# A change to a kernel

A Trainium2 kernel in Tile. Each change is traced through the code before it is run; then its result is given, and at the end why.

## The inputs

From the reference program:

~~~python
D_MODEL = 1024
BATCH = 1
SEQ = 1024
DEPTH = 1
HEAD_DIM = 64
ATTN_HEADS = 8
RWKV_HEADS = 8
ATTN_WIDTH = ATTN_HEADS * HEAD_DIM
RWKV_WIDTH = RWKV_HEADS * HEAD_DIM
MIX_WIDTH = ATTN_WIDTH + RWKV_WIDTH
DECAY_LORA = 64
ICLR_LORA = 64
GATE_LORA = 128
RWKV_COLS = 3 * RWKV_WIDTH + DECAY_LORA + ICLR_LORA + GATE_LORA
IN_COLS = 3 * ATTN_WIDTH + RWKV_COLS
DILATED_PATTERNS = ((128, 1), (512, 4), (2048, 16))
ATTN_BLOCK = 128
D_FF = -(-8 * D_MODEL // (3 * 256)) * 256
NORM_EPS = 1e-6
LNX_EPS = 64e-5
kernel_name = 'hymba_dilated_attn_rwkv7_swiglu'
_first_inputs = setup_inputs
_narrow_inputs = setup_inputs
~~~

The reference program's inputs, by name, type and shape:

~~~text
x: float32 [1, 1024, 1024]
norm1_g: float32 [1, 1024]
w_in: float32 [1, 1024, 3328]
q_norm_g: float32 [1, 64]
k_norm_g: float32 [1, 64]
attn_out_g: float32 [1, 512]
rwkv_mu: float32 [1, 1792]
w0: float32 [1, 512]
w2: float32 [1, 64, 512]
a0: float32 [1, 512]
a2: float32 [1, 64, 512]
g2: float32 [1, 128, 512]
k_k: float32 [1, 512]
k_a: float32 [1, 512]
r_k: float32 [1, 8, 64]
lnx_g: float32 [1, 512]
lnx_b: float32 [1, 512]
w_out: float32 [1, 1024, 1024]
norm2_g: float32 [1, 1024]
w_gate: float32 [1, 1024, 2816]
w_up: float32 [1, 1024, 2816]
w_down: float32 [1, 2816, 1024]
~~~

## The kernel

This version passes the check below. Parts that the changes do not touch are left out, as marked.

~~~python
import math
from contextlib import ExitStack
import concourse.bass as bass
import concourse.tile as tile
from concourse import mybir
from concourse._compat import with_exitstack
F32 = mybir.dt.float32
F32R = mybir.dt.float32r
AF = mybir.ActivationFunctionType
ALU = mybir.AluOpType
AX = mybir.AxisListType
PSUM = bass.MemoryType.PSUM
DRAM = bass.MemoryType.DRAM
S = 1024
D = 1024
KT = 8
DFF = 2816
NFF = DFF // 128
HB = 512
LC = 64
NC8 = HB // LC
NW = 7
NSB = 8
NRAW = 5
NVAL = 3
NPT = 4
GLAT = 5
HOLD = {"DVE": 200}
PASSES = 2
LATER = 1
GPOOL = 3
NFIRST = 3
NWARM = 18
NLAST = 2
NA = 2
NOPS = 5
NFRAW = 6
KAPPA = -0.5 * math.exp(-0.5)
V_MU, V_W0, V_A0, V_KK, V_KA, V_RK, V_QG, V_KG, NV = 0, 14, 18, 22, 26, 30, 34, 35, 36
C_ID, C_MASK, C_SCAN, C_MERGE, C_UINIT, C_PERM, NCST = 0, 128, 256, 768, 800, 928, 1060
NFIX = C_MASK
LAG = {"PE": 200, "ACT": 145, "DVE": 140, "POOL": 65, "SP": 900}
OWN = {"PE": 0, "ACT": 100, "DVE": 130, "POOL": 95, "SP": 900}
def bc(ap, shape):
    return ap.broadcast_to(shape)
class Op:
    def __init__(self, eng, name, fn, a, k):
        self.eng, self.name, self.fn, self.a, self.k = eng, name, fn, a, k
class Lane:
    def __init__(self, kind, eng):
        self.kind, self.eng = kind, eng
    def __getattr__(self, name):
        fn = getattr(self.eng, name)
        return lambda *a, **k: Op(self.kind, name, fn, a, k)
class Wait:
    def __init__(self, *marks):
        self.marks = marks
class Mark:
    def __init__(self, mark):
        self.mark = mark
class Get:
    def __init__(self, kind="bank", n=None):
        self.kind, self.n = kind, n
class Free:
    def __init__(self, tag, kind="bank"):
        self.tag, self.kind = tag, kind
class Stream:
    def __init__(self, gen, rank):
        self.gen, self.rank, self.head, self.t, self.done, self.gift = gen, rank, None, 0.0, False, None
class Flow:
    def __init__(self):
        self.now, self.clk, self.marks, self.streams = 0.0, {}, {}, []
        self.slots, self.keys, self.count, self.shared = {}, {}, {}, set()
        self.free, self.weights = {}, 0.0
    def tile(self, pool, shape, dtype, name, tag=None, bufs=1):
        tag = tag or name
        t = pool.tile(shape, dtype, name=name, tag=tag, bufs=bufs)
        n = self.count.get((id(pool), tag), 0)
        self.count[id(pool), tag] = n + 1
        self.keys[t.tensor.name] = id(pool), tag, n % bufs
        return t
    def add(self, rank, gen):
        s = Stream(gen, rank)
        s.t = self.now
        self.streams.append(s)
        self.streams.sort(key=lambda s: s.rank)
        return s
    def scan(self, op):
        def size(ap):
            n = 1
            for d in ap.shape[1:]:
                n *= d
            return n
        args = [("out" if i == 0 else "in", v) for i, v in enumerate(op.a)] + list(op.k.items())
        aps = [(k, v) for k, v in args if hasattr(v, "tensor")]
        op.wr = [self.keys[v.tensor.name] for k, v in aps if k in ("out", "accum_out") and v.tensor.name in self.keys]
        op.rd = [self.keys[v.tensor.name] for k, v in aps if k not in ("out", "accum_out") and v.tensor.name in self.keys]
        op.wr += [k for k in op.rd if k[0] in self.shared]
        n = max(size(v) for k, v in aps)
# ... lines 100 to 117 left out
    def advance(self, s):
        while s.head is None and not s.done:
            gift, s.gift = s.gift, None
            try:
                s.head = s.gen.send(gift)
            except StopIteration:
                s.done = True
            if isinstance(s.head, Mark):
                self.marks[s.head.mark] = s.t
                s.head = None
            elif isinstance(s.head, Free):
                self.free[s.head.kind][s.head.tag] = s.t
                s.head = None
            elif isinstance(s.head, Op):
                self.scan(s.head)
    def ready(self, s):
        op = s.head
        if isinstance(op, Wait):
            if any(m not in self.marks for m in op.marks):
                return None
            return max((self.marks[m] for m in op.marks), default=0.0)
        if isinstance(op, Get):
            t, n = sorted(self.free[op.kind].values()), op.n or 1
            return t[n - 1] if len(t) >= n else None
        r = self.clk.get(op.eng, 0.0)
        if op.eng == "SP":
            r = max(r, self.clk.get("queues", 0.0) - 3000)
        for keys, which in ((op.rd, 0), (op.wr, 0), (op.wr, 1)):
            for k in keys:
                if k in self.slots:
                    for e, t in self.slots[k][which].items():
                        if e != op.eng or (e == "SP" and (keys is op.rd or which)):
                            r = max(r, t + LAG[e] + (60 if op.eng == "PE" else 0))
                        elif keys is op.rd and which == 0:
                            r = max(r, t + OWN[e])
        return r
    def issue(self, s, r):
# ... lines 155 to 158 left out
        if isinstance(op, Get):
            free = self.free[op.kind]
            s.gift = sorted(free, key=free.get)[:op.n or 1]
            for tag in s.gift:
                del free[tag]
# ... lines 164 to 181 left out
    def emit(self, op):
        op.fn(*op.a, **op.k)
    def run(self, until):
        while True:
            best = None
            for s in self.streams:
                self.advance(s)
            held = {}
            for s in self.streams:
# ... lines 191 to 195 left out
                if isinstance(s.head, Op):
                    eng = s.head.eng
                    if eng in held and max(r, self.now) + s.head.cost > held[eng]:
                        continue
                    if eng in HOLD and s.rank == 3.1 and self.now < r <= self.now + HOLD[eng]:
                        held[eng] = min(r, held.get(eng, r))
                if best is None or r < best[0]:
                    best = r, s
                    if r <= self.now:
                        break
            self.streams = [s for s in self.streams if not s.done]
            if all(s.done for s in until):
                return
# ... lines 209 to 212 left out
def hymba_kernel(ctx: ExitStack, tc: tile.TileContext, x, w_in, w2a2, g2, w_out, w_gate, w_up,
# ... lines 214 to 217 left out
    ACT, DVE, POOL = Lane("ACT", nc.scalar), Lane("DVE", nc.vector), Lane("POOL", nc.gpsimd)
    PE, SP = Lane("PE", nc.tensor), Lane("SP", nc.sync)
    T = flow.tile
    const = ctx.enter_context(tc.tile_pool(name="const", bufs=1))
    psum = ctx.enter_context(tc.tile_pool(name="psum", bufs=1, space=PSUM))
    dram = ctx.enter_context(tc.tile_pool(name="dram", bufs=1, space=DRAM))
    flow.shared.add(id(psum))
    flow.free["bank"] = {f"bank{i}": 0.0 for i in range(4)}
    def bank(tag):
        return T(psum, [128, 512], F32, tag)
    cs = const.tile([128, NFIX], F32, name="cs")
    vc = const.tile([128, NV], F32, name="vc")
    ident = cs[:, C_ID:C_ID + 128]
    nhalf = const.tile([128, 16], F32, name="nhalf")
    omm = const.tile([128, 14], F32, name="omm")
    w0h = const.tile([128, 8], F32, name="w0h")
    kah = const.tile([128, 8], F32, name="kah")
    def col(i):
        return vc[:, i:i + 1]
    q_d = [dram.tile([512, S], F32, name=f"q{p}_d") for p in "hl"]
    k_d = [dram.tile([512, S], F32, name=f"k{p}_d") for p in "hl"]
    rkv_d = dram.tile([1536, S], F32, name="rkv_d")
    v_d = dram.tile([S, 1024], F32, name="v_d")
    mix_d = dram.tile([S, 512], F32, name="mix_d")
    h_d = dram.tile([DFF, S], F32, name="h_d")
    def pow_rsqrt(o, i):
        return POOL.tensor_tensor(out=o, in0=i, in1=nhalf[:, 0:o.shape[1]], op=ALU.pow)
    def split(src, hi, lo, eng=DVE):
        yield ACT.activation(hi, src, AF.Copy)
        yield eng.tensor_tensor(out=lo, in0=src, in1=hi.bitcast(F32), op=ALU.subtract)
    def passes(hi_a, lo_a, hi_b, lo_b):
        return ((hi_a, hi_b), (hi_a, lo_b), (lo_a, hi_b))
    def transposes(ps, src, n=4):
        for j in range(n):
            yield PE.transpose(out=ps[:, j * 128:(j + 1) * 128], in_=src[:, j * 128:(j + 1) * 128], identity=ident)
    def transpose_split(src, hi, lo, gain=None):
        for g in range(2):
            if gain:
                yield from gain(g)
            tag = yield Get()
            ps = bank(tag)
            yield from transposes(ps, src[:, 512 * g:512 * g + 512])
            n = 4 // len(hi[g])
            for j, (h, l) in enumerate(zip(hi[g], lo[g])):
                yield from split(ps[:, 128 * n * j:128 * n * j + 128 * n].rearrange("p (k t) -> p k t", k=n), h, l)
            yield Free(tag)
    def mm3(out, a, b, asl, bsl, ks=range(KT)):
        n, last = 0, 3 * len(ks) - 1
        for x_, y_ in passes(*a, *b):
            for k in ks:
                yield PE.matmul(out=out, lhsT=x_[:, k, asl], rhs=y_[:, k, bsl], start=(n == 0), stop=(n == last))
                n += 1
    def row_rsqrt(rs, ss, xt, sq):
        yield ACT.activation(sq, xt, AF.Square, accum_out=ss)
        yield POOL.tensor_scalar(out=ss, in0=ss, scalar1=1.0 / D, scalar2=1e-6, op0=ALU.mult, op1=ALU.add)
        yield pow_rsqrt(rs, ss)
    def norm_T(pool, xt, xn, gbc, hi, lo, e):
        rs = T(pool, [128, 1], F32, f"nrs{e}")
        yield from row_rsqrt(rs, T(pool, [128, 1], F32, f"nss{e}"), xt, xn)
        yield DVE.scalar_tensor_tensor(out=xn, in0=xt, scalar=rs[:, 0:1], in1=gbc, op0=ALU.mult, op1=ALU.mult)
        yield from transpose_split(xn, hi, lo)
    px = tc.tile_pool(name="px", bufs=1)
    PX = px.__enter__()
    p1 = tc.tile_pool(name="p1", bufs=1)
    P1 = p1.__enter__()
    def inputs(h, q, n):
        if h:
            return [T(P1, [128, 4, HB], F32R, f"xn1{q}{n}")]
        if q == 0:
            return [T(PX, [128, 4, HB], F32R, f"xn0{n}", tag="x0", bufs=2)]
        return [T(PX, [128, 2, HB], F32R, f"xn1{n}{j}", tag="x1", bufs=4) for j in range(2)]
    xin = [[[inputs(h, q, n) for n in "hl"] for q in range(2)] for h in range(2)]
    tc.swap_default_side()
    pr = tc.tile_pool(name="pr", bufs=1)
    PR = pr.__enter__()
    tc.swap_default_side()
    pw = tc.tile_pool(name="pw", bufs=1)
    PW = pw.__enter__()
    rc = PR.tile([128, C_UINIT - NFIX], F32, name="rc")
    smask = rc[:, 0:128]
    mmask = rc[:, C_MERGE - NFIX:C_MERGE - NFIX + 32]
    w2a2s = PR.tile([128, 512], F32, name="w2a2s")
    g2s = PR.tile([128, 512], F32, name="g2s")
# ... lines 301 to 308 left out
    nrs = PR.tile([128, 8], F32, name="nrs")
# ... lines 310 to 328 left out
    def settle():
        yield Wait("x")
        yield SP.dma_start(rc, cst[:, NFIX:C_UINIT])
        yield SP.dma_start(w2a2s, w2a2)
        yield SP.dma_start(g2s, g2)
        yield Mark("constants")
    def warm():
        z = T(PR, [128, HB], mybir.dt.bfloat16, "z", tag="kbT", bufs=2)
        yield POOL.memset(z, 0.0)
        ps = bank("mm1")
        for i in range(NWARM):
            yield PE.matmul(out=ps, lhsT=z[:, 0:128], rhs=z, start=(i == 0), stop=(i == NWARM - 1))
    def spread():
        ones = T(PR, [1, 128], F32, "ones", tag="Sp", bufs=2)
        yield POOL.memset(ones, 1.0)
        yield Wait("grow")
        for g in range(2):
            yield PE.matmul(out=gains[g], lhsT=ones, rhs=xts["grow"][:, 512 * g:512 * g + 512], start=True, stop=True)
        yield Mark("gains")
# ... lines 348 to 350 left out
        yield DVE.tensor_scalar(out=omm, in0=vc[:, V_MU:V_MU + 14], scalar1=-1.0, scalar2=1.0, op0=ALU.mult, op1=ALU.add)
        yield DVE.tensor_scalar(out=w0h, in0=vc[:, V_W0:V_W0 + 8], scalar1=0.5, scalar2=None, op0=ALU.mult)
        yield DVE.tensor_scalar(out=kah[:, 0:4], in0=vc[:, V_KA:V_KA + 4], scalar1=0.5, scalar2=None, op0=ALU.mult)
        yield DVE.tensor_scalar(out=kah[:, 4:8], in0=vc[:, V_KA:V_KA + 4], scalar1=-0.5, scalar2=1.0, op0=ALU.mult, op1=ALU.add)
# ... lines 355 to 363 left out
    def squares():
        sq = T(PR, [128, D], mybir.dt.bfloat16, "xsq", tag="rx")
        for i in range(8):
            yield Wait(("xin", i), *([("x", 3)] if i >= 4 else []))
            yield from row_rsqrt(nrs[:, i:i + 1], T(PR, [128, 1], F32, "nss", bufs=2), xts[i], sq)
            yield Mark(("rs", i))
    def norms(e):
        for i in range(e, 8, 4):
            h, o = i // 4, 128 * (i % 4)
            xn = xts[i]
            yield Wait(("rs", i), "gains")
            def gain(g):
                xg = xn[:, 512 * g:512 * g + 512]
                yield DVE.scalar_tensor_tensor(out=xg, in0=xg, scalar=nrs[:, i:i + 1], in1=gains[g], op0=ALU.mult, op1=ALU.mult)
            yield from transpose_split(xn, *[[[t[:, :, o:o + 128] for t in xin[h][q][n]] for q in range(2)] for n in range(2)], gain)
            yield Mark(("x", i))
# ... lines 380 to 386 left out
    def column(blk):
        if blk == "wa":
            return 1536 + 12 * 128
        if blk == "gl":
            return 1536 + 13 * 128
        if blk[0] == "rkv":
            return 1536 + blk[1] * 128
        if blk[0] == "qk":
            return 512 * blk[1] + 128 * blk[2]
        return 1024 + 128 * blk[1]
# ... lines 397 to 400 left out
    def fetch(n, q):
        c0 = column(blocks[turns[n][0]])
        raws[n, q] = T(PW, [128, 4, 128], F32, "inraw", bufs=2)
        yield SP.dma_start(raws[n, q], w_in_v[:, 4 * q:4 * q + 4, c0:c0 + 128])
        yield Mark(("inraw", n, q))
    def fetches():
        for n in range(1, len(turns)):
            for q in range(2):
                yield Wait(("inw", n - 1, q))
                yield from fetch(n, q)
    def load_in():
        for n in range(len(turns)):
            for q in range(2):
                yield Wait(("inraw", n, q))
                raw = raws.pop((n, q))
                if 2 * n + q >= 3:
                    yield Wait(("inused", 2 * n + q - 3))
                hi = T(PW, [128, 4, 128], F32R, "inhi", bufs=3)
                lo = T(PW, [128, 4, 128], F32R, "inlo", bufs=3)
                yield from split(raw, hi, lo, POOL)
                weights["in", n, q] = hi, lo
                yield Mark(("inw", n, q))
    def inproj():
        def product(u, h, n, q, c0=0, c1=HB):
            i = 0
            for a, b in passes(*weights["in", n, q], *xin[h][q]):
                for k in range(4):
                    yield PE.matmul(out=products[u, h][:, c0:c1], lhsT=a[:, k, :], rhs=b[k * len(b) // 4][:, k % (4 // len(b)), c0:c1],
                                    start=(q == 0 and i == 0), stop=(q == 1 and i == 11))
                    i += 1
# ... lines 431 to 534 left out
    def tokens(t):
        return t.rearrange("f (j r p) -> f j p r", j=4, r=4)
    def classes(t):
        return t.rearrange("f (r j p) -> f j p r", r=4, j=4)
    def tiles(t):
        return t.rearrange("f (r j p) -> f j r p", r=4, j=4)
    def feature_sums(sm, sq):
        tag = yield Get()
        ps = bank(tag)
        yield from transposes(ps, sq)
        yield DVE.tensor_reduce(out=sm, in_=ps.rearrange("p (a d) -> p a d", d=64), axis=AX.X, op=ALU.add)
        yield Free(tag)
    def head_spread(rs, ex):
        yield ACT.activation(ex, bc(rs.rearrange("p (a b) -> p a b", b=1), [128, 8, 64]), AF.Copy)
    units = {}
    ulist = [(b, h) for b in range(4) for h in range(2)]
    def rt(name, shape, bufs=1, tag=None):
        return T(PR, shape, F32, name, tag=tag, bufs=bufs)
# ... lines 553 to 671 left out
    def sides():
        for n in range(8):
# ... lines 674 to 687 left out
            VS = rt("VS", [128, 4, 2, 128], bufs=2)
# ... lines 689 to 712 left out
    def invert():
        for n in range(8):
# ... lines 715 to 718 left out
            U = rt("U", [128, 8, 16], bufs=2)
# ... lines 720 to 728 left out
            N = Nf.rearrange("p (s t) -> p s t", s=16)
# ... lines 730 to 744 left out
    def merge():
        W = T(PR, [128, NC8, 32], F32, "W")
# ... lines 747 to 749 left out
        for n in range(8):
# ... lines 751 to 759 left out
            V = rt("V", [128, NC8, 32])
# ... lines 761 to 767 left out
            P = rt("P", [128, NC8, 32], tag="V")
# ... lines 769 to 797 left out
    def chain():
        for n in range(8):
# ... lines 800 to 807 left out
            def vside(c):
                X = bank(f"chain{c % 2}")
                yield PE.matmul(out=X[:, 0:128], lhsT=M[:, 0, c, :], rhs=Vb[n % 2][:, c, :], start=True, stop=False, skip_group_check=True)
                return X, VS[:, c // 2, c % 2, :]
# ... lines 812 to 850 left out
        def b8(t):
            return bc(t.rearrange("p (a b) -> p a b", b=1), [128, t.shape[1], 64])
# ... lines 853 to 909 left out
    def fetch_values(hf, h, vv):
        cols, j0 = slice(128 * h, 128 * h + 128), 3 if hf else 0
        if hf:
            for j in range(4):
                yield SP.dma_start(vv[32 * j:32 * j + 32, 0:4, :].bitcast(F32), v_d[128 * j:128 * j + 128, cols].rearrange("(r p) c -> p r c", r=4))
        yield SP.dma_start(vv[:, hf * 4:, :].bitcast(F32), v_d[128 * j0:HB * (hf + 1), cols].rearrange("(j p) c -> p j c", p=128))
        values[hf, h] = vv
        yield Mark(("valued", hf, h))
    def value_load():
        for n, (hf, h) in enumerate(visits):
            yield Wait(("v", h // 2, 0), ("v", h // 2, 1))
            if n >= NVAL:
                yield Wait(*[("values", visits[n - NVAL][1], i) for i in parts_of(visits[n - NVAL][0])])
            vv = T(PA, [128, 9, 128], F32R, "vv", bufs=NVAL)
            yield from fetch_values(hf, h, vv[:, 0:9 if hf else 4, :])
    def parts_of(hf):
        return [4 * hf + i for i in range(4)] + ["far"] * hf
    def attn_load():
        for n, (hf, h) in enumerate(visits):
# ... lines 929 to 932 left out
            L = HB * (hf + 1)
# ... lines 934 to 939 left out
            KH, KL = kk[:, 0:S], kk[:, S:2 * S]
# ... lines 941 to 974 left out
    def tables():
        yield SP.dma_start(perm, cst[:, C_PERM:C_PERM + 132])
    def attend(w):
        while order:
            h, i0 = order.pop(0)
            slot = yield Get("sb")
            sb = T(PA, [128, S], F32, f"sb{slot}")
            if i0 == "far":
                yield from far(w, h, sb)
            else:
                yield from near(w, h, i0, [sb[:, HB:S], sb[:, 0:HB]])
            yield Free(slot, "sb")
    def near(w, h, i0, sb):
        hf, g, e = i0 // 4, h // 2, h % 2
        yield Wait(("head", hf, h))
        Q2, _, KH, KL, bias = heads[hf, h]
        den, so = stats[g]
        first = [0 if hf == 0 else 3 if i == 4 else 4 for i in (i0, i0 + 1)]
        def scores(t):
            i, j0 = i0 + t, first[t]
            tag = yield Get()
            work[t] = ps, _ = bank(tag), tag
            for q in range(j0 // 4, hf + 1):
                ja, jb = max(j0, 4 * q), min(i + 1, 4 * q + 4)
                for kk, st in ((KH, True), (KL, False)):
                    yield PE.matmul(out=ps[:, 128 * (ja - j0):128 * (jb - j0)], lhsT=Q2[:, i % 4 * 128:i % 4 * 128 + 128],
                                    rhs=kk[:, 128 * ja:128 * jb] if q else tiles(kk[:, 0:HB])[:, ja:jb], start=st, stop=not st)
        def softmax(t):
            i, mx = i0 + t, mxs[:, 2 * t:2 * t + 1]
            L = 128 * (i + 1 - first[t])
# ... lines 1005 to 1068 left out
        O = outs[g]
        yield DVE.tensor_reduce(out=O[:, i0:i0 + 2, e, :], in_=po[:, 256:512].rearrange("p (t s d) -> p t d s", t=2, s=2), axis=AX.X, op=ALU.add)
# ... lines 1071 to 1085 left out
    def far(w, h, sb):
        yield Wait(("head", 1, h))
        _, Qc, KH, KL, bias = heads[1, h]
        P, OT = sb[:, 0:HB], sb[:, HB:S]
        tag = yield Get()
        ps = bank(tag)
        for r in range(4):
            o = slice(128 * r, 128 * r + 128)
            for kk, st in ((KH, True), (KL, False)):
                yield PE.matmul(out=ps[:, o], lhsT=Qc[:, o], rhs=kk[:, o], start=st, stop=not st)
        st = T(PA, [128, 2, 4], F32, "fs", bufs=3)
        for r in range(4):
# ... lines 1098 to 1102 left out
        yield DVE.tensor_scalar(out=st[:, 0, :], in0=st[:, 0, :], scalar1=-1.0, scalar2=None, op0=ALU.mult)
# ... lines 1104 to 1107 left out
        yield DVE.tensor_tensor(out=bl, in0=bc(st.rearrange("p s (a r) -> p s a r", a=1), [128, 2, 4, 4]),
                                in1=bc(perm[:, 128:132].rearrange("p (b i a) -> p b i a", b=1, a=1), [128, 2, 4, 4]), op=ALU.mult)
        tag = yield Get()
        ps = bank(tag)
        yield from transposes(ps, P)
        tag2 = yield Get()
        pq = bank(tag2)
        yield PE.matmul(out=pq[:, 0:32], lhsT=perm[:, 0:128], rhs=bl.rearrange("p s i r -> p (s i r)"), start=True, stop=True)
        fst = T(PA, [128, 2, 4], F32, "fst", bufs=3)
        Of = T(PA, [128, 4, 64], F32, "Of", bufs=3)
# ... lines 1118 to 1123 left out
        pt = T(PA, [128, 2, 512], F32R, f"pt{slot}")
        yield ACT.activation(pt[:, 0, :], ps, AF.Copy)
        yield DVE.tensor_tensor(out=pt[:, 1, :], in0=ps, in1=pt[:, 0, :].bitcast(F32), op=ALU.subtract)
        yield Free(tag)
# ... lines 1128 to 1130 left out
        for r in range(4):
            o = slice(128 * r, 128 * r + 128)
            yield PE.matmul(out=po[:, o], lhsT=vv[:, r, :], rhs=pt[:, 0, o], start=True, stop=False, skip_group_check=True)
            yield PE.matmul(out=po[0:64, o], lhsT=vv[:, r, 0:64], rhs=pt[:, 1, o], start=False, stop=True, skip_group_check=True)
        yield Free(slot, "pt")
        yield ACT.activation(OT.rearrange("d (i r p) -> d i r p", i=4, r=4), tiles(po), AF.Copy)
        po = bank(tag2)
        yield from transposes(po, OT)
        yield DVE.tensor_reduce(out=Of, in_=po.rearrange("p (i s d) -> p i d s", i=4, s=2), axis=AX.X, op=ALU.add)
# ... lines 1140 to 1172 left out
    pacc = ctx.enter_context(tc.tile_pool(name="pacc", bufs=1, reuse_waits="tile"))
    po_ = tc.tile_pool(name="po", bufs=1, reuse_waits="tile")
    PO = po_.__enter__()
# ... lines 1176 to 1183 left out
    def fetch_wo():
        for m in range(16):
            n, h = m // 2, m % 2
            if m == 8:
                yield Wait(("outp", 0, LATER))
            if m >= NRAW:
                yield Wait(("wosplit", (m - NRAW) // 2, (m - NRAW) % 2))
            woraw[n, h] = raw = T(PO, [128, HB], F32, "woraw", bufs=NRAW)
            k = worder[n]
            yield SP.dma_start(raw, w_out[k * 128:(k + 1) * 128, h * HB:(h + 1) * HB])
            yield Mark(("woraw", n, h))
    def load_wo():
        for n, k in enumerate(worder):
            if n == 4:
                yield Wait(("outp", 0, 7))
            wo[k] = [T(PO, [128, D], F32R, f"wo{l}{k % 4}") for l in "hl"]
            for h in range(2):
                hs = slice(h * HB, (h + 1) * HB)
                yield Wait(("woraw", n, h))
                yield from split(woraw[n, h], wo[k][0][:, hs], wo[k][1][:, hs], POOL if n > 3 or h else DVE)
                yield Mark(("wosplit", n, h))
            yield Mark(("wo", k))
    def residual():
        for i in range(8):
            yield Wait(("mixed", 0, i), ("wo", 7))
            yield SP.dma_start(acc[i], x[i * 128:(i + 1) * 128, :])
            yield Mark(("residual", i))
    def mix_load():
        for i in range(8):
            yield Wait(*rounds[0][1][i], *([("mixed", 0, i - 2)] if i >= 2 else []))
            mixes[i] = T(PO, [128, 512], F32, "mixr", bufs=3)
            yield SP.dma_start(mixes[i], mix_d[i * 128:(i + 1) * 128, :])
            yield Mark(("mix", 0, i))
# ... lines 1217 to 1258 left out
    def add_up():
        for r, i in steps:
            yield Wait(("residual", i))
            for hf in range(2):
                hs = slice(hf * HB, (hf + 1) * HB)
                yield Wait(("osum", r, i, hf))
                ps, tag = sums[r, i, hf]
                yield DVE.tensor_tensor(out=acc[i][:, hs], in0=ps, in1=acc[i][:, hs], op=ALU.add)
                yield Free(tag)
                yield Mark(("added", r, i, hf))
    def norms2(e):
        for i in range(e, 4, 2):
            o = slice(128 * i, 128 * i + 128)
            yield Wait("g2", ("added", 1, i, 0), ("added", 1, i, 1))
            xn = T(pf, [128, D], F32, f"nxn{e}")
            yield from norm_T(pf, acc[i], xn, g2bc, *[[[ff[x][n][:, :, o]] for x in ("B11", "B21")] for n in range(2)], e)
            yield Mark(("x2", i))
    def combine(e):
        for i in range(4 + e, 8, 2):
            o = slice(128 * (i - 4), 128 * (i - 4) + 128)
            yield Wait(("added", 1, i, 0), ("added", 1, i, 1), ("x2", 2 + e))
            xn = T(pf, [128, D], F32, f"nxn{e}")
            rs = T(pf, [128, 1], F32, f"nrs{e}")
            yield from row_rsqrt(rs, T(pf, [128, 1], F32, f"nss{e}"), acc[i], xn)
            yield DVE.scalar_tensor_tensor(out=xn, in0=acc[i], scalar=rs[:, 0:1], in1=g2bc, op0=ALU.mult, op1=ALU.mult)
            tags = yield Get(n=2)
            ps = [bank(t) for t in tags]
            for q in range(2):
                yield from transposes(ps[q], xn[:, 512 * q:512 * q + 512])
            p12, p22 = [p.rearrange("p (k t) -> p k t", k=4) for p in ps]
            (h11, l11), (h21, l21), (h22, l22) = [[t[:, :, o] for t in ff[x]] for x in ("B11", "B21", "B22")]
            (h1, l1), (h2, l2), (h3, l3), (h4, l4) = [[t[:, :, o] for t in ff[x]] for x in ("T1", "T2", "T3", "T4")]
            tt = T(pf, [128, 2, 4, 128], F32, f"tt{e}", tag=f"nxn{e}")
            t1, t2 = tt[:, 0], tt[:, 1]
            yield Wait(("x2", i - 1))
            t3, t4 = [T(pf, [128, 4, 128], F32, f"t{j}") for j in (3, 4)]
            def less(o_, a_, b_, eng=DVE):
                return eng.tensor_tensor(out=o_, in0=a_, in1=b_, op=ALU.subtract)
            yield less(t1, p12, h11.bitcast(F32))
            yield POOL.tensor_tensor(out=t1, in0=t1, in1=l11.bitcast(F32), op=ALU.subtract)
            yield ACT.activation(h22, p22, AF.Copy)
            yield ACT.activation(t3, p22, AF.Copy)
            yield DVE.tensor_tensor(out=t3, in0=t3, in1=p12, op=ALU.subtract)
            yield less(t2, p22, t1)
            yield less(l22, p22, h22.bitcast(F32))
            for t in tags:
                yield Free(t)
            yield ACT.activation(h1, t1, AF.Copy)
            yield ACT.activation(h3, t3, AF.Copy)
            yield POOL.tensor_tensor(out=t4, in0=h21.bitcast(F32), in1=t2, op=ALU.subtract)
            yield less(l1, t1, h1.bitcast(F32))
            yield ACT.activation(h2, t2, AF.Copy)
            yield DVE.tensor_tensor(out=t4, in0=t4, in1=l21.bitcast(F32), op=ALU.add)
            yield less(l3, t3, h3.bitcast(F32), POOL)
            yield less(l2, t2, h2.bitcast(F32))
            yield ACT.activation(h4, t4, AF.Copy)
            yield less(l4, t4, h4.bitcast(F32))
            yield Mark(("x2", i))
    ph3 = [flow.add(3.8, fetch_wo()), flow.add(7.4, load_wo()), flow.add(7.5, mix_load()), flow.add(7.7, residual()), flow.add(7.7, mix_T()),
           flow.add(7.8, add_up()), flow.add(9.5, outproj())]
# ... lines 1319 to 1322 left out
    pa = tc.tile_pool(name="pa", bufs=1, reuse_waits="tile")
    PA = pa.__enter__()
    agb = T(PA, [128, 512], F32, "agb")
    perm = PA.tile([128, 132], F32, name="perm")
# ... lines 1327 to 1331 left out
    def first_round():
        yield Wait(("outp", 0, 7))
# ... lines 1334 to 1337 left out
    pf = ctx.enter_context(tc.tile_pool(name="pf", bufs=1, reuse_waits="tile"))
    wv = [w.rearrange("(q k p) c -> q p k c", q=2, p=128) for w in (w_gate, w_up)]
    ff = {x: [T(pf, [128, 4, HB], F32R, f"{x}{n}") for n in "hl"] for x in ("B11", "B21")}
    g2bc = T(pf, [128, D], F32, "g2bc")
    def load_g2():
        yield SP.dma_start(g2bc, bc(norm2_g, [128, D]))
        yield Mark("g2")
    def fresh(name, tag=None):
        return T(pf, [128, 4, 128], F32, name, tag=tag)
    fraws, nop, fops = {}, [0], {}
    pieces = [(p, 0, q) for p in range(NA) for q in range(2)] + [(p, 1, q) for p in range(NA) for q in range(2)]
    pieces += [(p, r, q) for p in range(NA, NFF) for r in range(2) for q in range(2)]
    blocks2 = [(th, f, j, "down") for th in range(2) for f in range(NFF) for j in range(3)]
    rawlist = pieces + blocks2
    def fetch_ff():
        for n, key in enumerate(rawlist):
            if n >= NFRAW:
                yield Wait(("rawfree", rawlist[n - NFRAW]))
            raw = T(pf, [128, 4, 128], F32, "fraw", bufs=NFRAW)
            if n < len(pieces):
                p, r, q = key
                yield SP.dma_start(raw, wv[r][q][:, :, p * 128:(p + 1) * 128])
            else:
                th, f, j = key[0:3]
                flat = raw.rearrange("p k t -> p (k t)")
                if j == 1:
                    yield Wait(("h", f, th))
                    yield SP.dma_start(flat, h_d[f * 128:(f + 1) * 128, th * HB:(th + 1) * HB])
                else:
                    yield SP.dma_start(flat, w_down[f * 128:(f + 1) * 128, j // 2 * HB:j // 2 * HB + HB])
            fraws[key] = raw
            yield Mark(("raw", key))
    def operand(key, src, eng):
        n = nop[0]
        nop[0] += 1
        if n >= NOPS:
            yield Wait(("opused", n - NOPS))
        hi = T(pf, [128, 4, 128], F32R, "oph", bufs=NOPS)
        lo = T(pf, [128, 4, 128], F32R, "opl", bufs=NOPS)
        yield from split(src, hi, lo, eng)
        fops[key] = hi, lo, n
        yield Mark(("op", key))
    def prepare_ff():
        def first(p):
            for q in range(2):
                yield Wait(("raw", (p, 0, q)))
                yield from operand((p, ("A11", "A12")[q]), fraws[p, 0, q], POOL)
        for p in range(NA):
            yield from first(p)
        for p in range(NFF):
            yield Wait(*[("raw", (p, r, q)) for r in range(2) for q in range(2)])
            a11, a12, a21, a22 = [fraws[p, r, q] for r in range(2) for q in range(2)]
            if p >= NA:
                yield from operand((p, "A11"), a11, POOL)
            s1 = fresh("sw1")
            yield POOL.tensor_tensor(out=s1, in0=a21, in1=a22, op=ALU.add)
            s2 = fresh("sw2")
            yield DVE.tensor_tensor(out=s2, in0=s1, in1=a11, op=ALU.subtract)
            yield from operand((p, "S2"), s2, DVE)
            if p >= NA:
                yield from operand((p, "A12"), a12, POOL)
            s3 = fresh("sw3")
            yield POOL.tensor_tensor(out=s3, in0=a11, in1=a21, op=ALU.subtract)
            yield Mark(("rawfree", (p, 0, 0)))
            yield Mark(("rawfree", (p, 1, 0)))
            yield from operand((p, "S3"), s3, DVE)
            yield from operand((p, "S1"), s1, DVE)
            yield from operand((p, "A22"), a22, POOL)
            yield Mark(("rawfree", (p, 1, 1)))
            s4 = fresh("sw4", "sw3")
            yield DVE.tensor_tensor(out=s4, in0=a12, in1=s2, op=ALU.subtract)
            yield Mark(("rawfree", (p, 0, 1)))
            yield from operand((p, "S4"), s4, DVE)
        for key in blocks2:
            yield Wait(("raw", key))
            yield from operand(key, fraws[key], DVE)
            yield Mark(("rawfree", key))
    flow.add(7, load_g2())
    first = [flow.add(8.05, norms2(e)) for e in range(2)]
    flow.add(20, fetch_ff())
    flow.add(20.5, prepare_ff())
    flow.run(ph3 + first)
    tc.swap_default_side()
    po_.__exit__(None, None, None)
    tc.swap_default_side()
    PG = ctx.enter_context(tc.tile_pool(name="pg", bufs=1, reuse_waits="tile"))
    ff.update({x: [T(PG, [128, 4, HB], F32R, f"{x}{n}") for n in "hl"] for x in ("B22", "T1", "T2", "T3", "T4")})
    for e in range(2):
        flow.add(8.05, combine(e))
    banks2 = {}
    plan = [(p, x) for x in ("P1", "P2") for p in range(NA)]
    for p in range(NFF):
        plan += [(p, x) for x in ("P1", "P6", "P2", "P7", "P5", "P4", "P3") if p >= NA or x not in ("P1", "P2")]
    terms = {"P1": ("A11", "B11", "a", None), "P2": ("A12", "B21", "a", "s1"), "P3": ("S4", "B22", "d", "C22"),
             "P4": ("A22", "T4", "c", "u3"), "P5": ("S1", "T1", "d", None), "P6": ("S2", "T2", "b", None), "P7": ("S3", "T3", "c", None)}
    def ffproj():
        for p, x in plan:
            w, b, acc_, taken = terms[x]
            yield Wait(("op", (p, w)), *[("x2", i) for i in (range(4) if b in ("B11", "B21") else range(4, 8))])
            if taken:
                yield Wait((taken, p))
                ps = banks2[p, acc_][0]
            else:
                tag = yield Get()
                ps = bank(tag)
                banks2[p, acc_] = ps, tag
            wh, wl, n = fops[p, w]
            i = 0
            for a_, b_ in passes(wh, wl, *ff[b]):
                for k in range(4):
                    yield PE.matmul(out=ps, lhsT=a_[:, k, :], rhs=b_[:, k, :], start=(i == 0 and not taken), stop=(i == 11), skip_group_check=True)
                    i += 1
            yield Mark(("opused", n))
            yield Mark((x, p))
    sg0, s1s = {}, {}
    def gates():
        for x, p in [(x, p) for x in range(2) for p in range(NA)] + [(x, p) for p in range(NA, NFF) for x in range(2)]:
            yield Wait((("P1", "P2")[x], p))
            ps, tag = banks2[p, "a"]
            if x == 0:
                if p >= NA:
                    yield Wait(("u2", p - NA))
                s1s[p] = T(PG, [128, HB], F32, "first", bufs=NA)
                yield ACT.activation(s1s[p], ps, AF.Copy)
                yield Mark(("s1", p))
            else:
                if p >= NA:
                    yield Wait(("h", p - NA, 0))
                sg0[p] = T(PG, [128, HB], F32, "sg0", bufs=NA)
                yield ACT.activation(sg0[p], ps, AF.Silu)
                yield Free(tag)
                yield Mark(("sg0", p))
    def hidden():
        def plus(o, p, name, other):
            return DVE.tensor_tensor(out=o, in0=banks2[p, name][0], in1=other, op=ALU.add)
        for p in range(NFF):
            rows = slice(p * 128, (p + 1) * 128)
            yield Wait(("P6", p), ("s1", p), *[("x2", i) for i in range(4, 8)])
            uu = T(pf, [128, 2, HB], F32, "uu", tag="nxn0")
            u2, u3 = uu[:, 0, :], uu[:, 1, :]
            yield plus(u2, p, "b", s1s[p])
            yield Free(banks2[p, "b"][1])
            yield Mark(("u2", p))
            yield Wait(("P7", p))
            yield plus(u3, p, "c", u2)
            yield Mark(("u3", p))
            yield Wait(("P5", p))
            up1 = T(pf, [128, 2, HB], F32, "up1", tag="nxn1")
            c22, c12 = up1[:, 0, :], up1[:, 1, :]
            yield plus(c22, p, "d", u3)
            yield Mark(("C22", p))
            yield Wait(("P4", p), ("sg0", p))
            c21 = T(pf, [128, HB], F32, "up0", tag="g2bc")
            yield plus(c21, p, "c", u2)
            yield Free(banks2[p, "c"][1])
            yield POOL.tensor_tensor(out=c21, in0=c21, in1=sg0[p], op=ALU.mult)
            yield SP.dma_start(h_d[rows, 0:HB], c21)
            yield Mark(("h", p, 0))
            yield Wait(("P3", p))
            yield plus(c12, p, "d", u2)
            yield Free(banks2[p, "d"][1])
            yield ACT.activation(c12, c12, AF.Silu)
            yield DVE.tensor_tensor(out=c22, in0=c22, in1=c12, op=ALU.mult)
            yield SP.dma_start(h_d[rows, HB:S], c22)
            yield Mark(("h", p, 1))
    downs = {}
    def down():
        yield Wait(("P3", NFF - 1))
        for th in range(2):
            for f in range(NFF):
                d0, h, d1 = [(th, f, j, "down") for j in range(3)]
                for hf, d in enumerate((d0, d1)):
                    for i in range(4):
# ... lines 1511 to 1515 left out
                        m = 0
                        for a_, b_ in passes(*fops[h][0:2], *fops[d][0:2]):
                            yield PE.matmul(out=downs[th, i, hf][0], lhsT=a_[:, i, :], rhs=b_.rearrange("p k t -> p (k t)"),
                                            start=(f == 0 and m == 0), stop=(f == NFF - 1 and m == 2), skip_group_check=True)
                            m += 1
                        if f == NFF - 1:
                            yield Mark(("dsum", th, i, hf))
                    if hf == 0:
                        yield Mark(("opused", fops[d0][2]))
                for key in (h, d1):
                    yield Mark(("opused", fops[key][2]))
    def finals():
        for th in range(2):
            for hf in range(2):
                for i in range(4):
                    j = 4 * th + i
                    cs_ = slice(hf * HB, (hf + 1) * HB)
                    yield Wait(("dsum", th, i, hf))
                    ps, tag = downs[th, i, hf]
                    yield DVE.tensor_tensor(out=acc[j][:, cs_], in0=ps, in1=acc[j][:, cs_], op=ALU.add)
                    yield Free(tag)
                    yield SP.dma_start(out[j * 128:(j + 1) * 128, cs_], acc[j][:, cs_])
    flow.run([flow.add(21, gates()), flow.add(22, hidden()), flow.add(22.5, finals()), flow.add(24, down()), flow.add(25, ffproj())])
_INS = ["x", "w_in", "w2a2", "g2", "w_out", "w_gate", "w_up", "w_down", "vecs", "norm1_g", "norm2_g",
# ... lines 1540 to 1558 left out
    mult = ((d >= 0) & (d <= 128)).astype(np.int64) + ((d >= 0) & (d <= 512) & (d % 4 == 0)) + ((d >= 0) & (d % 16 == 0))
# ... lines 1560 to 1562 left out
def _layout(inputs):
# ... lines 1564 to 1569 left out
    cols += [np.tile(a[n].reshape(64), 2)[:, None] for n in ("q_norm_g", "k_norm_g")]
# ... lines 1571 to 1575 left out
def kernel(**inputs):
    import concourse.bacc as _bacc
    from concourse.bass_utils import run_bass_kernel_spmd as _run
    w = _layout(inputs)
    nc = _bacc.Bacc("TRN2", target_bir_lowering=False, num_devices=1)
    arrays = {f"in_{n}_dram": w[n] for n in _INS}
    args = [nc.dram_tensor(f"in_{n}_dram", w[n].shape, mybir.dt.from_np(w[n].dtype), kind="ExternalInput").ap() for n in _INS]
    args.append(nc.dram_tensor("out_0_dram", (S, D), F32, kind="ExternalOutput").ap())
    with tile.TileContext(nc) as tc:
        hymba_kernel(tc, *args)
    r = _run(nc, [arrays], core_ids=[0])
    return r.results[0]["out_0_dram"].reshape(1, S, D)
~~~

## The check

Each version is built for the chip and then run in the instruction-level simulator with its race detector on. The run must end, and the outputs must be finite and agree with the reference within bounds. A version can fail by a data race, a semaphore race, a deadlock, NaN or inf, wrong values, a read of memory that it has not written, or a refusal by the build. The simulator fills memory that was never written with NaN and refuses most reads of bytes that still belong to an earlier tile. Tile gives a tile its slot at its first write; tiles of one tag take their slots in the order in which the code first writes them, while other ready work may be reordered; a deadlock over slots is found when the kernel is built.

## Change 1, to the kernel above

~~~diff
--- before.py
+++ after.py
@@ -32,7 +32,7 @@
 NFIRST = 3
 NWARM = 18
 NLAST = 2
-NA = 2
+NCL = 2
 NOPS = 5
 NFRAW = 6
 KAPPA = -0.5 * math.exp(-0.5)
@@ -1290,8 +1290,7 @@
             (h1, l1), (h2, l2), (h3, l3), (h4, l4) = [[t[:, :, o] for t in ff[x]] for x in ("T1", "T2", "T3", "T4")]
             tt = T(pf, [128, 2, 4, 128], F32, f"tt{e}", tag=f"nxn{e}")
             t1, t2 = tt[:, 0], tt[:, 1]
-            yield Wait(("x2", i - 1))
-            t3, t4 = [T(pf, [128, 4, 128], F32, f"t{j}") for j in (3, 4)]
+            t3, t4 = T(pf, [128, 4, 128], F32, f"t3{e}", tag=f"sw{e + 1}"), t1
             def less(o_, a_, b_, eng=DVE):
                 return eng.tensor_tensor(out=o_, in0=a_, in1=b_, op=ALU.subtract)
             yield less(t1, p12, h11.bitcast(F32))
@@ -1305,8 +1304,8 @@
                 yield Free(t)
             yield ACT.activation(h1, t1, AF.Copy)
             yield ACT.activation(h3, t3, AF.Copy)
+            yield less(l1, t1, h1.bitcast(F32))
             yield POOL.tensor_tensor(out=t4, in0=h21.bitcast(F32), in1=t2, op=ALU.subtract)
-            yield less(l1, t1, h1.bitcast(F32))
             yield ACT.activation(h2, t2, AF.Copy)
             yield DVE.tensor_tensor(out=t4, in0=t4, in1=l21.bitcast(F32), op=ALU.add)
             yield less(l3, t3, h3.bitcast(F32), POOL)
@@ -1345,8 +1344,9 @@
     def fresh(name, tag=None):
         return T(pf, [128, 4, 128], F32, name, tag=tag)
     fraws, nop, fops = {}, [0], {}
-    pieces = [(p, 0, q) for p in range(NA) for q in range(2)] + [(p, 1, q) for p in range(NA) for q in range(2)]
-    pieces += [(p, r, q) for p in range(NA, NFF) for r in range(2) for q in range(2)]
+    corners = [(0, 0), (1, 0), (0, 1), (1, 1)]
+    pieces = [(p, r, q, "K") for p in range(NCL) for r, q in corners] + [(p, r, q, "L") for p in range(NCL) for r in range(2) for q in range(2)]
+    pieces += [(p, r, q, "S") for p in range(NCL, NFF) for r in range(2) for q in range(2)]
     blocks2 = [(th, f, j, "down") for th in range(2) for f in range(NFF) for j in range(3)]
     rawlist = pieces + blocks2
     def fetch_ff():
@@ -1355,7 +1355,7 @@
                 yield Wait(("rawfree", rawlist[n - NFRAW]))
             raw = T(pf, [128, 4, 128], F32, "fraw", bufs=NFRAW)
             if n < len(pieces):
-                p, r, q = key
+                p, r, q, _ = key
                 yield SP.dma_start(raw, wv[r][q][:, :, p * 128:(p + 1) * 128])
             else:
                 th, f, j = key[0:3]
@@ -1378,35 +1378,34 @@
         fops[key] = hi, lo, n
         yield Mark(("op", key))
     def prepare_ff():
-        def first(p):
-            for q in range(2):
-                yield Wait(("raw", (p, 0, q)))
-                yield from operand((p, ("A11", "A12")[q]), fraws[p, 0, q], POOL)
-        for p in range(NA):
-            yield from first(p)
-        for p in range(NFF):
-            yield Wait(*[("raw", (p, r, q)) for r in range(2) for q in range(2)])
-            a11, a12, a21, a22 = [fraws[p, r, q] for r in range(2) for q in range(2)]
-            if p >= NA:
-                yield from operand((p, "A11"), a11, POOL)
+        for key in pieces[0:8 * NCL]:
+            p, r, q, kind = key
+            yield Wait(("raw", key))
+            yield from operand((p, f"{kind}{r}{q}"), fraws[key], POOL)
+            yield Mark(("rawfree", key))
+        yield Wait(*[("x2", i) for i in range(4, 8)])
+        for p in range(NCL, NFF):
+            keys_ = [(p, r, q, "S") for r in range(2) for q in range(2)]
+            yield Wait(*[("raw", key) for key in keys_])
+            a11, a12, a21, a22 = [fraws[key] for key in keys_]
+            yield from operand((p, "A11"), a11, POOL)
             s1 = fresh("sw1")
             yield POOL.tensor_tensor(out=s1, in0=a21, in1=a22, op=ALU.add)
             s2 = fresh("sw2")
             yield DVE.tensor_tensor(out=s2, in0=s1, in1=a11, op=ALU.subtract)
             yield from operand((p, "S2"), s2, DVE)
-            if p >= NA:
-                yield from operand((p, "A12"), a12, POOL)
+            yield from operand((p, "A12"), a12, POOL)
             s3 = fresh("sw3")
             yield POOL.tensor_tensor(out=s3, in0=a11, in1=a21, op=ALU.subtract)
-            yield Mark(("rawfree", (p, 0, 0)))
-            yield Mark(("rawfree", (p, 1, 0)))
+            yield Mark(("rawfree", keys_[0]))
+            yield Mark(("rawfree", keys_[2]))
             yield from operand((p, "S3"), s3, DVE)
             yield from operand((p, "S1"), s1, DVE)
             yield from operand((p, "A22"), a22, POOL)
-            yield Mark(("rawfree", (p, 1, 1)))
+            yield Mark(("rawfree", keys_[3]))
             s4 = fresh("sw4", "sw3")
             yield DVE.tensor_tensor(out=s4, in0=a12, in1=s2, op=ALU.subtract)
-            yield Mark(("rawfree", (p, 0, 1)))
+            yield Mark(("rawfree", keys_[1]))
             yield from operand((p, "S4"), s4, DVE)
         for key in blocks2:
             yield Wait(("raw", key))
@@ -1425,54 +1424,80 @@
     for e in range(2):
         flow.add(8.05, combine(e))
     banks2 = {}
-    plan = [(p, x) for x in ("P1", "P2") for p in range(NA)]
-    for p in range(NFF):
-        plan += [(p, x) for x in ("P1", "P6", "P2", "P7", "P5", "P4", "P3") if p >= NA or x not in ("P1", "P2")]
-    terms = {"P1": ("A11", "B11", "a", None), "P2": ("A12", "B21", "a", "s1"), "P3": ("S4", "B22", "d", "C22"),
-             "P4": ("A22", "T4", "c", "u3"), "P5": ("S1", "T1", "d", None), "P6": ("S2", "T2", "b", None), "P7": ("S3", "T3", "c", None)}
+    plan = [(p, f"{x}{j}") for x in "KL" for p in range(NCL) for j in range(1, 5)]
+    plan += [(p, x) for p in range(NCL, NFF) for x in ("P1", "P6", "P2", "P7", "P5", "P4", "P3")]
+    terms = {"K1": ("K00", "B11", "a", True, None), "K2": ("K10", "B11", "e", True, None), "K3": ("K01", "B21", "a", False, "s1"),
+             "K4": ("K11", "B21", "e", False, "q1"), "L1": ("L00", "T1", "d", True, None), "L2": ("L01", "B22", "d", False, None),
+             "L3": ("L10", "T1", "f", True, None), "L4": ("L11", "B22", "f", False, None),
+             "P1": ("A11", "B11", "a", True, None), "P2": ("A12", "B21", "a", False, "s1"), "P3": ("S4", "B22", "d", False, "C22"),
+             "P4": ("A22", "T4", "c", False, "u3"), "P5": ("S1", "T1", "d", True, None), "P6": ("S2", "T2", "b", True, None),
+             "P7": ("S3", "T3", "c", True, None)}
     def ffproj():
         for p, x in plan:
-            w, b, acc_, taken = terms[x]
+            w, b, acc_, begins, taken = terms[x]
             yield Wait(("op", (p, w)), *[("x2", i) for i in (range(4) if b in ("B11", "B21") else range(4, 8))])
             if taken:
                 yield Wait((taken, p))
-                ps = banks2[p, acc_][0]
-            else:
+            if begins:
                 tag = yield Get()
-                ps = bank(tag)
-                banks2[p, acc_] = ps, tag
+                banks2[p, acc_] = bank(tag), tag
+            ps = banks2[p, acc_][0]
             wh, wl, n = fops[p, w]
             i = 0
             for a_, b_ in passes(wh, wl, *ff[b]):
                 for k in range(4):
-                    yield PE.matmul(out=ps, lhsT=a_[:, k, :], rhs=b_[:, k, :], start=(i == 0 and not taken), stop=(i == 11), skip_group_check=True)
+                    yield PE.matmul(out=ps, lhsT=a_[:, k, :], rhs=b_[:, k, :], start=(i == 0 and begins), stop=(i == 11), skip_group_check=True)
                     i += 1
             yield Mark(("opused", n))
             yield Mark((x, p))
-    sg0, s1s = {}, {}
+    sg0, s1s, q1s = {}, {}, {}
+    def taken_(store, p, name):
+        store[p] = T(PG, [128, HB], F32, "first", bufs=4)
+        yield ACT.activation(store[p], banks2[p, name][0], AF.Copy)
     def gates():
-        for x, p in [(x, p) for x in range(2) for p in range(NA)] + [(x, p) for p in range(NA, NFF) for x in range(2)]:
-            yield Wait((("P1", "P2")[x], p))
-            ps, tag = banks2[p, "a"]
-            if x == 0:
-                if p >= NA:
-                    yield Wait(("u2", p - NA))
-                s1s[p] = T(PG, [128, HB], F32, "first", bufs=NA)
-                yield ACT.activation(s1s[p], ps, AF.Copy)
-                yield Mark(("s1", p))
-            else:
-                if p >= NA:
-                    yield Wait(("h", p - NA, 0))
-                sg0[p] = T(PG, [128, HB], F32, "sg0", bufs=NA)
-                yield ACT.activation(sg0[p], ps, AF.Silu)
-                yield Free(tag)
-                yield Mark(("sg0", p))
+        for p in range(NFF):
+            classical = p < NCL
+            yield Wait(("K1" if classical else "P1", p))
+            if not classical:
+                yield Wait(("h", NCL - 1, 1) if p < NCL + 4 else ("u2", p - 4))
+            yield from taken_(s1s, p, "a")
+            yield Mark(("s1", p))
+            if classical:
+                yield Wait(("K2", p))
+                yield from taken_(q1s, p, "e")
+                yield Mark(("q1", p))
+            yield Wait(("K3" if classical else "P2", p))
+            if p >= 2:
+                yield Wait(("h", p - 2, 0))
+            sg0[p] = T(PG, [128, HB], F32, "sg0", bufs=2)
+            yield ACT.activation(sg0[p], banks2[p, "a"][0], AF.Silu)
+            yield Free(banks2[p, "a"][1])
+            yield Mark(("sg0", p))
+            if classical:
+                yield Wait(("K4", p))
+                yield DVE.tensor_tensor(out=sg0[p], in0=banks2[p, "e"][0], in1=sg0[p], op=ALU.mult)
+                yield Free(banks2[p, "e"][1])
+                yield SP.dma_start(h_d[p * 128:(p + 1) * 128, 0:HB], sg0[p])
+                yield Mark(("h", p, 0))
     def hidden():
         def plus(o, p, name, other):
             return DVE.tensor_tensor(out=o, in0=banks2[p, name][0], in1=other, op=ALU.add)
-        for p in range(NFF):
+        for p in range(NCL):
+            yield Wait(("L2", p), *[("x2", i) for i in range(4, 8)])
+            up1 = T(pf, [128, 2, HB], F32, "up1", tag="nxn1")
+            c22, c12 = up1[:, 0, :], up1[:, 1, :]
+            yield plus(c12, p, "d", s1s[p])
+            yield Free(banks2[p, "d"][1])
+            yield ACT.activation(c12, c12, AF.Silu)
+            yield Wait(("L4", p))
+            yield plus(c22, p, "f", q1s[p])
+            yield Free(banks2[p, "f"][1])
+            yield DVE.tensor_tensor(out=c22, in0=c22, in1=c12, op=ALU.mult)
+            yield SP.dma_start(h_d[p * 128:(p + 1) * 128, HB:S], c22)
+            yield Mark(("h", p, 1))
+        for p in range(NCL, NFF):
             rows = slice(p * 128, (p + 1) * 128)
-            yield Wait(("P6", p), ("s1", p), *[("x2", i) for i in range(4, 8)])
+            yield Wait(("P6", p), ("s1", p))
             uu = T(pf, [128, 2, HB], F32, "uu", tag="nxn0")
             u2, u3 = uu[:, 0, :], uu[:, 1, :]
             yield plus(u2, p, "b", s1s[p])
~~~

### Trace

1. The diff, hunk by hunk.
   - `NA` becomes `NCL = 2`.
   - `combine`: `Wait(("x2", i - 1))` goes. `t3` moves to tag `sw{e+1}` of `pf`, and `t4` becomes an alias of `t1`.
   - `combine`: `less(l1, t1, ...)` moves ahead of the POOL write of `t4`.
   - `pieces`: 4-tuples of kind K, L or S. Column blocks 0 and 1 of `w_gate` and `w_up` are fetched twice.
   - `fetch_ff`: unpacks four fields.
   - `prepare_ff`: 16 plain operands first, then a wait on x2 4..7, then the S pieces for p = 2..21.
   - `plan`, `terms`, `ffproj`: new products K1..K4 and L1..L4, accumulators "e" and "f", and a `begins` flag apart from `taken`.
   - `gates`: tag `first` goes from 2 to 4 slots and also holds `q1s`. `sg0` is multiplied in place and stored to `h_d`.
   - `hidden`: a two-trip classical loop, then p from 2.

2. Does aliasing `t4` to `t1` destroy a value still needed? After its in-place POOL subtract, the reads of t1 are `less(t2, p22, t1)`, `ACT.activation(h1, t1)` and `less(l1, t1, h1)`. All three are emitted before `POOL.tensor_tensor(out=t4, in0=h21, in1=t2)`. After that only t4's own readers remain: the add of l21, then h4 and l4. The moved line for l1 is what keeps T1's low part right. The tile framework sees the same bytes under one tile, so the POOL write waits for the DVE and ACT reads.

3. What did the removed wait guard? It kept the two `combine` streams off the single slots `t3` and `t4`. Now e=0 uses `sw1` and e=1 uses `sw2`, while t4 lies in `tt` under `nxn{e}`. Within one stream, i=4 ends with l4 and `Mark(("x2", 4))` before i=6 begins, and l3, the last read of t3, is emitted before that. The slot is never asked for while a read of it is still to be emitted.

4. Can `fresh("sw1")` interleave with t3? In `prepare_ff` every `fresh` now follows `yield Wait(*[("x2", i) for i in range(4, 8)])`. So t3 tiles are first written for i=4..7, and only then s1 and s2. Both shapes are [128,4,128] F32, 2048 bytes. That wait closes it.

5. Could that wait cause a cycle? x2 4..7 needs `added` marks, `("x2", 2+e)` from the finished first run, and two banks taken at once by `Get(n=2)`. Nothing there needs prepare, unless ffproj keeps banks for ever. ffproj takes a0 and e0; gates frees a0 after K3 and e0 after K4. The next pair is a1 and e1. K products use only B11 and B21, so they need x2 0..3 and run without combine. L1 is the first product that waits for 4..7, and by then all K banks can be freed. Taking d and f holds nothing that combine needs. `down` accumulates eight (i, hf) sums over f, so eight banks exist by then; the lines that hand them over are left out.

6. Operand ring, NOPS = 5. Preparation order for p=0 is K00, K10, K01, K11 (n=0..3), and for p=1 the same (4..7). L00, L01, L10, L11 follow as 8..11 and 12..15. The plan runs K1..K4 of p=0, of p=1, then L1..L4 of each, and `terms` maps them in just that order. n=5 waits on opused 0, marked after K1 of p=0. n=15 waits on opused 10. For p=2: A11, S2, A12, S3, S1, A22, S4 are n=16..22 and the plan has P1, P6, P2, P7, P5, P4, P3, the same order. The last p=21 is alike. There is no inversion.

7. Raw ring, NFRAW = 6. There are 8 K, 8 L and 80 S entries. Raw n=6 waits on the rawfree of entry 0, marked right after its operand. For p=2 the entries are 16..19; entry 19 waits on entry 13, an L piece freed before x2 is waited for. For p=3, entries 20..23: entry 23 waits on entry 17, `(2,0,1,"S")`, freed after s4. That needs s4, which needs only p=2's raws. The "down" keys differ in the last field. `rawfree` covers all four `keys_`: 0 and 2 after s3, by which A11, s2 and s3 have read a11, and s1 and s3 have read a21; 3 after A22; 1 after s4 and A12. It holds.

8. Are the values right? Gate tokens 0..511: K00·B11 + K01·B21 in bank "a". Up: K10·B11 + K11·B21 in "e". For tokens 512.. the product L00·T1 + L01·B22 in "d", with T1 = B12 − B11, plus s1 = A11·B11, gives A11·B12 + A12·B22. Likewise "f" plus q1 = A21·B11 gives A21·B12 + A22·B22. Is s1 copied before K3 adds to it? K3 has `taken = "s1"` and K4 has "q1", so the copies are emitted first. Silu of c12 times c22 is the wanted hidden value.

9. PSUM flags. `begins` is True for K1, K2, L1, L3, P1, P5, P6, P7, each of which takes a fresh bank. The others use `start=False` on a bank whose 512 columns the first product wrote. The Trainium skill's page on PSUM says that such a matmul accumulates where the bit is set and that VectorE and ScalarE accesses leave bits alone. L2 on L1's bank follows directly, with no other group in that bank. `bank` covers all 512 columns, so no second group's first matmul can clear them. P3 still waits for C22 and P4 for u3.

10. `first`, 4 slots: s1_0, q1_0, s1_1, q1_1 fill 0..3. s1_2..s1_5 take 0..3, each behind `("h", 1, 1)`, which hidden marks after reading all four. s1_6 takes slot 0 behind `("u2", 2)`, the only read of s1_2; s1_21 takes s1_17's slot behind `("u2", 17)`. Order of first writes matches.

11. `sg0`, 2 slots. sg0_2 waits on `("h", 0, 0)`, marked after the store from sg0_0. sg0_3 waits on h(1,0). sg0_4 waits on h(2,0), after the POOL multiply. The new DVE multiply has one PSUM input and one SBUF input, F32, in place; a single PSUM tensor input is legal for VectorE. All (p,0) and (p,1) marks that `fetch_ff` awaits exist.

12. `hidden` p=0 waits x2 4..7 before `up1` takes `nxn1`, so no combine tile of that tag comes later. `uu` and `up0` come later still. c12 and c22 are each written before being read. For p=2 the dropped x2 wait is implied, since the same generator passed it at p=0. Gates p=2 waits on h(1,1), hidden's first loop needs only L products and s1, q1 of 0 and 1: no cycle.

13. Space. `pf` loses tags t3 and t4, 4096 bytes; `pg` gains two `first` slots, 4096 bytes. Both are live together, so the late peak is unchanged, and the `po` phase has less. Old `NA` uses in printed lines are all replaced; any in left-out lines cannot be seen.

14. Weighing: no step ended in a fault. The riskiest new access is the POOL write to `t4` over `t1`, closed by moving `less(l1, t1, ...)` ahead; next is t3 in `sw1`/`sw2`, closed by the x2 wait in `prepare_ff`. The forecast is a pass, with the left-out lines as the residual doubt.

Verdict before the run: it passes the check (chance of passing: 90 in 100).

### Result

The version passed the check. It also gave the right result on a Trainium2 chip.

## Why change 1 passed

A near version was refused by the build:

~~~text
ValueError: Not enough space for pool "pg" with 92 kb per partition, max_allocated=0 in MemoryType.SB. There was 90.875 kb per partition left
  Pool allocated at kernel.py:1422
  line 1610, in kernel: hymba_kernel(tc, *args)
~~~

From that version to this one:

~~~diff
--- before.py
+++ after.py
@@ -1291,5 +1291,5 @@
             tt = T(pf, [128, 2, 4, 128], F32, f"tt{e}", tag=f"nxn{e}")
             t1, t2 = tt[:, 0], tt[:, 1]
-            t3, t4 = [T(pf, [128, 4, 128], F32, f"t{j}{e}", tag=f"sw{2 * e + j - 2}") for j in (3, 4)]
+            t3, t4 = T(pf, [128, 4, 128], F32, f"t3{e}", tag=f"sw{e + 1}"), t1
             def less(o_, a_, b_, eng=DVE):
                 return eng.tensor_tensor(out=o_, in0=a_, in1=b_, op=ALU.subtract)
@@ -1305,6 +1305,6 @@
             yield ACT.activation(h1, t1, AF.Copy)
             yield ACT.activation(h3, t3, AF.Copy)
+            yield less(l1, t1, h1.bitcast(F32))
             yield POOL.tensor_tensor(out=t4, in0=h21.bitcast(F32), in1=t2, op=ALU.subtract)
-            yield less(l1, t1, h1.bitcast(F32))
             yield ACT.activation(h2, t2, AF.Copy)
             yield DVE.tensor_tensor(out=t4, in0=t4, in1=l21.bitcast(F32), op=ALU.add)
@@ -1404,5 +1404,5 @@
             yield from operand((p, "A22"), a22, POOL)
             yield Mark(("rawfree", keys_[3]))
-            s4 = fresh("sw4")
+            s4 = fresh("sw4", "sw3")
             yield DVE.tensor_tensor(out=s4, in0=a12, in1=s2, op=ALU.subtract)
             yield Mark(("rawfree", keys_[1]))
~~~

Space is where it could most easily have broken. Pool `pg` holds ten [128, 4, 512] four-byte tiles, 80 KiB per partition, plus four `first` slots, 8 KiB, and two `sg0` slots, 4 KiB: 92 KiB. The near version had exactly that `pg`, and the message leaves 90.875 kb, so 1.125 short.

Its `pf` had four 2 KiB tags: `t3`/`t4` under `tag=f"sw{2 * e + j - 2}"` gave sw1 to sw4, and `fresh("sw4")` used the fourth. This version keeps `fresh("sw4", "sw3")` and puts only `t3` in sw1 and sw2, so `pf` is 2 KiB smaller. That leaves 92.875 by count, 0.875 to spare. The rule, that a pool must fit what the live pools leave, comes from the message.

The price is `t4` living in `t1`. The moved `yield less(l1, t1, h1.bitcast(F32))` now precedes the POOL write to `t4`; with the old order l1 would be formed from overwritten bytes (not run). The tags shared with `prepare_ff` are held apart by `yield Wait(*[("x2", i) for i in range(4, 8)])`, which puts every `fresh` after both combine streams.

The trace in hindsight. Step 13 decided it: two `pf` tags go, 2 × 2048 = 4096 bytes, and `pg` gains two `first` slots, 4096 bytes, so the late total equals that of the passing kernel. It did not form the 92 KiB sum or see how small the margin is. Step 2 closed the alias and step 4 the shared tags. Step 5's remark on eight banks rested on lines of `down` that are left out, and step 13 could not see left-out uses of `NA`; the build and the run settle both doubts for this version, and the chip gave the right result.

To carry over. When a change adds slots to a late pool, add up that pool and every tag removed from or added to pools still live beside it; when a temporary is then aliased to save space, check that the last read of the old value is emitted before the new write.
